# A change to a kernel

A Trainium2 kernel in raw Bass. Each change is traced through the code before it is run; then its result is given, and at the end why.

## The inputs

From the reference program:

~~~python
D_MODEL = 1024
BATCH = 1
SEQ = 1024
DEPTH = 2
DEC_BATCH = 8
DEC_SEQ = 1
PAST_LEN = 256
PAGE_SIZE = 128
N_A_LAYERS = DEPTH // 2
N_B_LAYERS = DEPTH - N_A_LAYERS
HG_HEADS = 8
HG_DK = D_MODEL // HG_HEADS
HG_DV = D_MODEL // HG_HEADS
CHUNK = 64
DA_HEADS = 4
DA_HEAD_DIM = D_MODEL // (2 * DA_HEADS)
Q_BLOCK = 128
N_BUCKETS = 32
MAX_DISTANCE = 128
D_FF = ((-(-8 * D_MODEL // 3)) + 255) // 256 * 256
EPS = 1e-6
kernel_name = 'yoco_hgrn2_diffattn_decode_step'
_drawn_inputs = setup_inputs
def setup_inputs(seed: int = 0) -> dict:
    key = jax.random.key(seed)
    ks = jax.random.split(key, 26)
    n_pages = PAST_LEN // PAGE_SIZE
    n_used = DEC_BATCH * n_pages
    n_pool = n_used + max(1, n_used // 4)
    f32 = jnp.float32
    def nrm(k, shape, scale):
        return jax.random.normal(k, shape, f32) * scale
    def gain(k, shape):
        return 1.0 + 0.02 * jax.random.normal(k, shape, f32)
    kv_shape = (n_pool, PAGE_SIZE, DA_HEADS, 2 * DA_HEAD_DIM)
    page_table = jax.random.permutation(ks[5], n_pool)[:n_used].reshape(DEC_BATCH, n_pages).astype(jnp.int32)
    return {
        'x_prompt': nrm(ks[0], (BATCH, SEQ, D_MODEL), 1.0),
        'x_sample': nrm(ks[1], (DEC_BATCH, DEC_SEQ, D_MODEL), 1.0),
        'cache_k': nrm(ks[2], kv_shape, 1.0),
        'cache_v': nrm(ks[3], kv_shape, 1.0),
        'state_hgrn': nrm(ks[4], (N_A_LAYERS, DEC_BATCH, HG_HEADS, HG_DK, HG_DV), 0.3),
        'page_table': page_table,
        'w_in_a': nrm(ks[6], (N_A_LAYERS, D_MODEL, 4 * D_MODEL), D_MODEL ** -0.5),
        'lower_bound': nrm(ks[7], (N_A_LAYERS + 1, D_MODEL), 0.1),
        'gnorm_a': gain(ks[8], (N_A_LAYERS, D_MODEL)),
        'w_out_a': nrm(ks[9], (N_A_LAYERS, D_MODEL, D_MODEL), D_MODEL ** -0.5),
        'w_q_b': nrm(ks[10], (N_B_LAYERS, D_MODEL, D_MODEL), D_MODEL ** -0.5),
        'lambda_q1': nrm(ks[11], (N_B_LAYERS, DA_HEAD_DIM), 0.1),
        'lambda_k1': nrm(ks[12], (N_B_LAYERS, DA_HEAD_DIM), 0.1),
        'lambda_q2': nrm(ks[13], (N_B_LAYERS, DA_HEAD_DIM), 0.1),
        'lambda_k2': nrm(ks[14], (N_B_LAYERS, DA_HEAD_DIM), 0.1),
        'subln_b': gain(ks[15], (N_B_LAYERS, 2 * DA_HEAD_DIM)),
        'w_out_b': nrm(ks[16], (N_B_LAYERS, D_MODEL, D_MODEL), D_MODEL ** -0.5),
        'kv_norm': gain(ks[17], (D_MODEL,)),
        'w_kv': nrm(ks[18], (D_MODEL, 2 * D_MODEL), D_MODEL ** -0.5),
        'rel_bias': nrm(ks[19], (N_BUCKETS, DA_HEADS), 0.5),
        'norm_mix': gain(ks[20], (DEPTH, D_MODEL)),
        'norm_ffn': gain(ks[21], (DEPTH, D_MODEL)),
        'w_gate_up': nrm(ks[22], (DEPTH, D_MODEL, 2 * D_FF), D_MODEL ** -0.5),
        'w_down': nrm(ks[23], (DEPTH, D_FF, D_MODEL), D_FF ** -0.5),
        'norm_final': gain(ks[24], (D_MODEL,)),
    }
def setup_inputs(seed=0):
    import zlib
    import numpy as np
    out = dict(_drawn_inputs(seed))
    spreads = {}
    factors = {'gnorm_a': 4.17,
     'lambda_q2': 64.0,
     'lambda_k2': 29.721,
     'subln_b': 28.805,
     'kv_norm': 2.875,
     'norm_ffn': 2.76,
     'norm_final': 7.886,
     'lambda_q1': 2.81}
    for name, (base, spread) in spreads.items():
        noise = np.random.default_rng([zlib.crc32(name.encode()), seed]).standard_normal(out[name].shape)
        drawn = base * np.exp(spread * noise) if base else spread * noise
        out[name] = __import__('jax').numpy.asarray(drawn.astype(out[name].dtype))
    for name, factor in factors.items():
        out[name] = (out[name] * factor).astype(out[name].dtype)
    return out
~~~

## The kernel

This version passes the check below. Parts that the changes do not touch are left out, as marked.

~~~python
import math
from contextlib import ExitStack
import numpy as np
import concourse.bass as bass
from concourse import mybir
F32 = mybir.dt.float32
F32R = mybir.dt.float32r
BF16 = mybir.dt.bfloat16
I32 = mybir.dt.int32
U16 = mybir.dt.uint16
ALU = mybir.AluOpType
ACT = mybir.ActivationFunctionType
AX = mybir.AxisListType.X
P = 128
D = 1024
C = D // P
SEQ = 1024
NB = SEQ // P
DEC = 8
T = SEQ + DEC
# ... lines 21 to 25 left out
AH = 4
PAST = 256
PAGE = 128
NPG = PAST // PAGE
# ... lines 30 to 51 left out
def build(nc, i, o):
    ctx = ExitStack()
    with ctx:
# ... lines 55 to 64 left out
        X = place("resid", [P, C, T])
# ... lines 66 to 71 left out
        WST = place("w_stage", [P, SLAB])
# ... lines 73 to 105 left out
        def sem(name):
            return ctx.enter_context(nc.semaphore(name))
# ... lines 108 to 137 left out
        hg_p_full = sem("hg_p_full")
        hg_spread_done = sem("hg_spread_done")
        hg_s_ready = sem("hg_s_ready")
        hg_vt_full = sem("hg_vt_full")
        hg_vt_ready = sem("hg_vt_ready")
        hg_kst_full = sem("hg_kst_full")
        hg_kst_ready = sem("hg_kst_ready")
        hg_kv_full = sem("hg_kv_full")
        hg_state_ready = sem("hg_state_ready")
        hg_state_out = sem("hg_state_out")
        hg_o_full = sem("hg_o_full")
        hg_o_copied = sem("hg_o_copied")
        hg_vb_full = sem("hg_vb_full")
        s0_in = sem("s0_in")
        hg_s0f = sem("hg_s0f")
        hg_s1_ready = sem("hg_s1_ready")
        s1_out = sem("s1_out")
        hg_os_full = sem("hg_os_full")
        hg_os_copied = sem("hg_os_copied")
        hg_osq = sem("hg_osq")
        hg_on_full = sem("hg_on_full")
        hg_oln = sem("hg_oln")
        hg_ors = sem("hg_ors")
        hg_on = sem("hg_on")
        hg_head_done = sem("hg_head_done")
        hg_o_out = sem("hg_o_out")
        woa_full = sem("woa_full")
        woa_free = sem("woa_free")
        q_full = sem("q_full")
        q_free = sem("q_free")
        q_sample = sem("q_sample")
        kv_full = sem("kv_full")
        kv_free = sem("kv_free")
        kv_turned = sem("kv_turned")
        kv_rows = sem("kv_rows")
        k_out = [sem(f"k_out{s}") for s in range(2)]
        v_out = [sem(f"v_out{s}") for s in range(2)]
        new_turned = sem("new_turned")
        new_rows = sem("new_rows")
        new_out = sem("new_out")
        d_halves = sem("d_halves")
        d_pe, d_act, d_dve = sem("d_pe"), sem("d_act"), sem("d_dve")
        D_PE = {"logit_full": 1, "bias_full": 2, "a_full": 3, "o_full": 4, "ss_full": 5}
        D_ACT = {"bias": 1, "exp": 2, "at": 3, "rows": 4, "sq": 5, "ss": 6, "rstd": 7, "hi": 9, "squares": 10}
        D_DVE = {"rel": 1, "prod": 2, "max": 3, "weights": 4, "diag": 5, "a": 6, "o": 7, "ss_sum": 8, "scaled": 9, "split": 10}
        wob_full = sem("wob_full")
        wob_free = sem("wob_free")
        ffn_gscaled = sem("ffn_gscaled")
        ffn_uscaled = sem("ffn_uscaled")
        late_ss_full = sem("late_ss_full")
        late_ln = sem("late_ln")
        late_rs = sem("late_rs")
        fin_ready = sem("fin_ready")
        fin_ss_full = sem("fin_ss_full")
        fin_ln = sem("fin_ln")
        fin_rs = sem("fin_rs")
        at_s_full = sem("at_s_full")
        at_av_full = sem("at_av_full")
        at_turned = sem("at_turned")
        at_ot_turned = sem("at_ot_turned")
        rel_in = sem("rel_in")
        rel_ready = sem("rel_ready")
        dist_full = sem("dist_full")
        bias_ready = sem("bias_ready")
        at_logits = sem("at_logits")
        at_a = sem("at_a")
        at_at = sem("at_at")
        at_ot = sem("at_ot")
        at_o = sem("at_o")
        c31_in = sem("c31_in")
        dist_ready = sem("dist_ready")
        bias_dma = sem("bias_dma")
        at_max = sem("at_max")
        at_exp = sem("at_exp")
        at_ms = sem("at_ms")
        at_var = sem("at_var")
        at_ln = sem("at_ln")
        at_scaled = sem("at_scaled")
        at_rstd = sem("at_rstd")
        at_small = sem("at_small")
# ... lines 218 to 225 stand in the diff
        v_scaled = sem("v_scaled")
        v_summed = sem("v_summed")
        d_rel_in = sem("d_rel_in")
        pt_in = sem("pt_in")
        pv_full = sem("pv_full")
        pg_scored = sem("pg_scored")
        k_page_in = [sem(f"k_page_in{s}") for s in range(2)]
        v_page_in = [sem(f"v_page_in{s}") for s in range(4)]
        xs_in = sem("xs_in")
        const_step = sem("const_step")
        consts = sem("consts")
        vec_in = sem("vec_in")
        vec_full = sem("vec_full")
        lam_full = sem("lam_full")
        ys_full = sem("ys_full")
        vec_ready = sem("vec_ready")
        vec_exp = sem("vec_exp")
        vec_step = sem("vec_step")
        chunk_in = [sem(f"chunk_in{c}") for c in range(C)]
        io_full = [sem(f"io_full{s}") for s in range(2)]
        io_copied = [sem(f"io_copied{s}") for s in range(2)]
        y_out = [sem(f"y_out{s}") for s in range(2)]
        OPENED = 1
        def vec(n):
            return CT[:, 8 * n:8 * n + 8]
        G_MIX0, G_MIX1, G_FFN0, G_FFN1, G_KV, G_FIN, G_GN, LB0, LB1 = range(9)
        SUBLN = 72
        def tile(t):
            return slice(t * TS, (t + 1) * TS)
        def rows_tile(t):
            return slice(384 * t, min(T, 384 * (t + 1)))
        S_HG, S_WOA, S_F0 = 0, 16, 21
        EARLY = 6
        S_Q = S_F0 + 3 * NPAIR
        S_KV, S_WOB, S_F1 = S_Q + 4, S_Q + 12, S_Q + 18
        NSLAB = S_F1 + 3 * NPAIR
        IN_ORDER = (0, 3, 1, 2)
        w = [arena]
        def part(name, shape, dt=F32):
            t = at(name, shape, dt, w[0])
            w[0] += int(np.prod(shape[1:])) * (2 if dt == BF16 else 4)
            assert w[0] <= arena + 65536
            return t
        xs = part("x_stage", [P, NB, D])
        xss = part("x_stage_sample", [DEC, D])
        w[0] = arena
        Q = [part(f"hg_q{s}", [P, T]) for s in range(2)]
        K = [part(f"hg_k{s}", [P, T]) for s in range(2)]
        G = [part(f"hg_gate{s}", [P, T]) for s in range(2)]
        F = part("hg_f", [P, T])
        V = part("hg_v", [P, T])
        O = part("hg_o", [P, T])
        assert w[0] >= arena + (NB + 1) * D * 4
        VT = part("v_tok", [P, NB, P])
        SA = part("hg_scores", [P, SEQ])
        HKT = part("k_tok", [P, NB, P])
        ST = part("hg_states", [P, NB, P])
        S0 = part("state_sample", [P, DEC, P])
        TOT = [None] + [part(f"block_decay{l}", [P, SEQ >> l]) for l in range(1, NL + 1)]
        lmask = [part(f"level_mask{l}", [P, P // 2], BF16) for l in range(NL)]
        dmask = part("diagonal_mask", [P, P], BF16)
        SQN = 6
        SQ = at("squares", [P, SQN, T], F32, arena + 65536 - SQN * T * 4)
        w[0] = arena
        HH = [part(f"h_hi{s}", [P, 2, T], F32R) for s in range(2)]
        HL = [part(f"h_lo{s}", [P, 2, T], F32R) for s in range(2)]
        SIL = part("silu_gate", [P, T])
        w[0] = arena
        KTB, VTOK = [], []
        for s in range(2):
            KTB.append(part(f"k_feat{s}", [P, 2, T]))
            VTOK.append(part(f"v_rows{s}", [P, NB, 256]))
        VF = [part(f"v_feat{c}", [P, 384]) for c in range(2)]
        TKS = [part(f"k_rows{s}", [P, 3, P]) for s in range(2)]
        PB = part("probs", [P, 3, SEQ])
        AT = part("a_tok", [P, NB, P])
        BT = part("near_bias", [P, AH, 256])
        OSQ = part("o_square", [P, 256])
        QA = at("q_all", [P, C, T], F32, x_at)
        pb_at = arena + 16512 + 16384 + 3072 + 3072
# ... lines 306 to 309 left out
        KPG = [[at(f"k_page{g}", [P, D], F32, arena + g * 4096) for g in range(NPG)], [WST[:, g * D:(g + 1) * D] for g in range(NPG)]]
        KPAIR = (0, 1, 0, 1, 0, 1, 0, 0)
        QBC = [at(f"d_q_all{s}", [P, D], F32, arena + 8192 + s * 4096) for s in range(2)]
# ... lines 313 to 323 left out
        STS = part("d_scores_tok", [P, 2, 64])
# ... lines 325 to 345 left out
        SQF = at("squares_b", [P, 3, SEQ], F32, arena + 52224)
# ... lines 347 to 367 left out
        SCORES_MID = {1: 0, 2: 2, 3: 4, 4: 6, 5: 7}
        SCORES_END = {1: 1, 2: 3, 3: 5}
        LAST = (AH - 1) * NB
        EARLY_ROWS = 6
# ... lines 372 to 382 left out
        def block_span(b):
            return slice(b * P, T if b == NB - 1 else (b + 1) * P)
        @block.sync
        def _(sp):
            def slab(n, parts):
                sp.wait_ge(w_split, n + OPENED)
                for dst, src in parts:
                    sp.dma_start(dst, src).then_inc(w_staged, 16)
# ... lines 391 to 450 left out
            def page(cache, dst, signal, b, g):
                pid = sp.value_load(PT[0:1, 2 * b + g:2 * b + g + 1], min_val=0, max_val=i["cache_k"].shape[0] - 1)
                sp.dma_start(dst[:], cache[bass.ds(pid, 1)].squeeze(0)).then_inc(signal, 16)
            def query(b):
                sp.dma_start(QBC[b % 2][:], bass.AP(q_rows.tensor, b * D, [[0, P], [1, D]])).then_inc(dq_in[b % 2], 16)
# ... lines 456 to 463 left out
            def k_pages(b):
                pair = KPAIR[b]
                users = [u for u in range(b) if KPAIR[u] == pair]
                if users:
                    sp.wait_ge(pg_scored, users[-1] + 1 + OPENED)
                page(kc, KPG[pair][0], k_page_in[pair], b, 0)
                if users:
                    sp.wait_ge(d_halves, users[-1] + 1)
                page(kc, KPG[pair][1], k_page_in[pair], b, 1)
# ... lines 473 to 476 left out
            for b in range(1, DEC):
                k_pages(b)
                if b + 1 < DEC and b:
                    sp.wait_ge(pg_scored, b + OPENED)
                    query(b + 1)
                if b == 6:
                    sp.wait_ge(d_halves, 6)
# ... lines 484 to 490 left out
            sp.wait_ge(pg_scored, DEC + OPENED)
            sp.wait_ge(d_halves, DEC)
# ... lines 493 to 511 left out
        def _(pool):
# ... lines 513 to 539 left out
            def split(n, cols=SLAB, gain=None):
# ... lines 541 to 557 left out
                quarter = cols // 4
                parts = [slice(u * quarter, (u + 1) * quarter) for u in range(4)]
# ... lines 560 to 591 left out
        def _(pe):
# ... lines 593 to 631 left out
            def retire(signal, done):
                pe.wait_ge(signal, done)
                pe.sem_inc(w_used, 1)
            def ffn(ph, n0):
                F = 0 if ph == "f0" else 2 * NPAIR
# ... lines 637 to 731 left out
            def hg_diagonal(h):
# ... lines 733 to 735 left out
                for c in range(NB):
                    cs = slice(c * P, (c + 1) * P)
# ... lines 738 to 777 left out
            def hg_output(h):
                pe.wait_ge(hg_s_ready, (h + 1) * (NL + 1))
                for c in range(NB):
                    dst, cs = PS[:, 3 + c // 4, (c % 4) * P:(c % 4 + 1) * P], slice(c * P, (c + 1) * P)
                    last = pe.matmul(dst, VT[:, c, :], SA[:, cs], start=True, stop=(c == 0))
                    if c:
                        pe.wait_ge(hg_state_ready, h * NB + c)
                        last = pe.matmul(dst, ST[:, c - 1, :], Q[h % 2][:, cs], start=False, stop=True)
# ... lines 786 to 905 left out
            def kv_group(g):
# ... lines 907 to 916 left out
                cols = rows_tile(t)
                for k in range(C):
                    last = split_product(PS[:, g % 2, 0:cols.stop - cols.start], wh[:, k, u % 2, :], wl[:, k, u % 2, :],
                                         XH[:, k, cols], XL[:, k, cols], k == 0, k == C - 1)
# ... lines 921 to 1020 left out
            def d_logits():
                pe.wait_ge(pg_scored, DEC + OPENED)
                pe.wait_ge(d_halves, DEC)
                for g in range(NPG):
                    pe.transpose(PS[0:64, 3, g * P:(g + 1) * P], STS[:, g, :], ident[:])
# ... lines 1026 to 1058 left out
            def wob_group(w):
                s, m, t = WOB_TILES[w]
                n, cols = S_WOB + s, rows_tile(t)
# ... lines 1062 to 1074 left out
                for k in range(C):
                    last = split_product(PS[:, w % 3, 0:cols.stop - cols.start], wh[:, k, m % 2, :], wl[:, k, m % 2, :],
                                         XH[:, k, cols], XL[:, k, cols], k == 0, k == C - 1)
# ... lines 1078 to 1110 left out
            for b in range(NB + 1):
                dst, span = PS[0:P if b < NB else DEC, 3, b:b + 1], slice(b * P, min(T, (b + 1) * P))
                pe.matmul(dst, RS[:, span], ones[:, 0:1], start=True, stop=False)
                last = pe.matmul(dst, SQ[:, (C - 1) % SQN, span], ones[:, 0:1], start=False, stop=True)
# ... lines 1115 to 1123 left out
        def _(act):
# ... lines 1125 to 1137 left out
            for b in range(NB):
                act.wait_ge(chunk_in[b], 16)
                a.activation(XH32[:, b, 0:SEQ], xs[:, b, :], ACT.Square, accum_out=frs[:, b:b + 1]).then_inc(x_squared, 1)
            act.wait_ge(xs_in, 16)
            a.activation(XL32[0:DEC, 0, 0:SEQ], xss[:], ACT.Square, accum_out=frs[0:DEC, NB:NB + 1]).then_inc(x_squared, 1)
# ... lines 1143 to 1166 left out
            def finish_projection(ph, norm_ph, gain):
                for m in range(C):
# ... lines 1169 to 1171 left out
                    a.activation(XH[:, m, :], X[:, m, :], ACT.Copy, scale=vec(gain)[:, m:m + 1]).then_inc(hi_ready, 1)
                    square(norm_ph, m)
            def finish_last():
                for m in range(C):
                    act.wait_ge(ffn_down_free, m * 3 + (2 * NPAIR * 12 + 24 * (NPAIR - 1) + 5))
                    square("fin", m)
                    a.activation(XL32[:, m, :], X[:, m, :], ACT.Copy, scale=vec(G_FIN)[:, m:m + 1]).then_inc(fin_ready, 1)
# ... lines 1179 to 1193 left out
            def hg_evacuate(h, q):
# ... lines 1195 to 1207 left out
                dst, func = ((Q[h % 2], ACT.Silu), (G[h % 2], ACT.Silu), (F, ACT.Sigmoid), (V, ACT.Copy))[r]
                act.wait_ge(hg_full, h * 12 + q + 1)
                a.activation(dst[:, tile(t)], PS[:, t, 0:TS], func).then_inc(hg_free, 1)
# ... lines 1211 to 1295 left out
            def ffn(ph):
                F = 0 if ph == "f0" else 2 * NPAIR
# ... lines 1298 to 1312 left out
            ffn("f0")
            finish_first()
            late_norm("kv")
            act.dma_start(OH[:], i["distance_onehots"]).then_inc(rel_in, 16)
            act.dma_start(RBX[0:NBUCKET, :], i["rel_bias"]).then_inc(rel_in, 16)
            act.wait_ge(dist_ready, 1)
            act.dma_start(dist_rows, DR[:]).then_inc(bias_dma, 16)
            act.wait_ge(bias_dma, 16)
            act.dma_start(HK[:], bass.AP(dist_rows.tensor, 0, [[1, P], [384, AH], [1, 256]])).then_inc(bias_dma, 16)
            act.wait_ge(q_free, 24)
            a.copy(QS[:], QA[:, :, SEQ:T]).then_inc(q_sample, 1)
            def q_rows_out():
                act.wait_ge(dq_full, 1)
                a.copy(QR[:].rearrange("p (u n) -> p u n", u=2), PS[0:DEC, 5:7, :]).then_inc(dq_copied, 1)
                act.wait_ge(dq_copied, 1)
                act.dma_start(q_rows, QR[:]).then_inc(dq_stored, 16)
                act.dma_start(DOH[:], i["distance_onehots"][:, 384:384 + PAST + 1]).then_inc(d_rel_in, 16)
                act.dma_start(DRB[0:NBUCKET, :], i["rel_bias"]).then_inc(d_rel_in, 16)
            k_rows = o["new_k_prompt"].rearrange("a (b p) h d -> p (a b) (h d)", p=P)
            v_rows = o["new_v_prompt"].rearrange("a (b p) h d -> p (a b) (h d)", p=P)
            def kv_copy(g):
                h, r = g // 12, g % 12
                t, u = r // 4, r % 4
                count, m = 3 if t < 2 else 2, 2 * h + u % 2
                blocks = slice(3 * t, 3 * t + count)
                turned = PS[:, 2, 0:count * P].rearrange("p (b n) -> p b n", b=count)
                if u < 2:
                    kk = 6 * h + 2 * t + u
                    if kk >= 2:
                        act.wait_ge(k_out[kk % 2], 16 * (kk // 2))
                    act.wait_ge(kv_turned, g + 1)
                    a.copy(TKS[kk % 2][:, 0:count, :], turned).then_inc(kv_rows, 1)
                    act.wait_ge(kv_rows, g + 1)
                    act.dma_start(k_rows[:, blocks, m * P:(m + 1) * P], TKS[kk % 2][:, 0:count, :]).then_inc(k_out[kk % 2], 16)
                else:
                    dst = VTOK[h % 2][:, blocks, (u - 2) * P:(u - 1) * P]
                    if h >= 2:
                        act.wait_ge(v_out[h % 2], 16 * 6)
                    act.wait_ge(kv_turned, g + 1)
                    a.copy(dst, turned).then_inc(kv_rows, 1)
                    act.wait_ge(kv_rows, g + 1)
                    act.dma_start(v_rows[:, blocks, m * P:(m + 1) * P], dst).then_inc(v_out[h % 2], 16)
            def at_exps(i):
                n = i % NB
                act.wait_ge(at_max, i + 1)
                for e in range(2):
                    last = a.activation(PB[:, i % 2 + e, 0:(n + 1) * P], PB[:, i % 2 + e, 0:(n + 1) * P], ACT.Exp,
                                        bias=stat[:, i % 2, e:e + 1], accum_out=stat[:, i % 2, 2 + e:3 + e])
                last.then_inc(at_exp, 1)
            def at_copy_weights(i):
                n = i % NB
                act.wait_ge(at_turned, i + 1 + OPENED)
                act.wait_ge(at_av_full, i + OPENED)
                for u in range(n // 4 + 1):
                    k = min(4, n + 1 - 4 * u)
                    last = a.copy(AT[:, 4 * u:4 * u + k, :], PS[:, 3 + u, 0:k * P].rearrange("p (b n) -> p b n", b=k))
                last.then_inc(at_at, 1)
            def at_square(i):
                h, n = i // NB, i % NB
                act.wait_ge(at_ot, i + 1 + OPENED)
                act.wait_ge(at_var, h)
                a.activation(OSQ[:].rearrange("p (c n) -> p c n", c=2), QA[:, 2 * h:2 * h + 2, n * P:(n + 1) * P], ACT.Square,
                             scale=1.0 / 16, accum_out=ms[:, n:n + 1]).then_inc(at_ms, 1)
            def at_factor(k, cols=slice(0, NB)):
                act.wait_ge(at_var, k)
                a.activation(rfac[:, cols], rfac[:, cols], ACT.Ln).then_inc(at_ln, 1)
                act.wait_ge(at_ln, k)
                a.activation(rfac[:, cols], rfac[:, cols], ACT.Exp, scale=-0.5).then_inc(at_rstd, 1)
            def at_gain(i, bank=2, turned=0, at=0):
                h, n = i // NB, i % NB
                act.wait_ge(at_ot_turned, max(i + 1, turned) + OPENED)
                for c in range(2):
                    last = a.activation(QA[:, 2 * h + c, n * P:(n + 1) * P], PS[:, bank, at + c * P:at + (c + 1) * P],
                                        ACT.Copy, scale=lam[:, 4 + c:5 + c])
                last.then_inc(at_o, 1)
            def wob_hi(c):
                cols = slice(0, SEQ if c < 6 else EARLY_ROWS * P)
                a.copy(XH[:, c, cols], QA[:, c, cols]).then_inc(hi_ready, 1)
            def x_reload(c):
                act.wait_ge(operand_split, hi_before("wob") + c + 1)
# ... lines 1393 to 1405 stand in the diff
            kv_copy(2)
            at_exps(0)
            act.wait_ge(dq_stored, 16)
            for item in range(AH * NB):
                h, n = item // NB, item % NB
                if h and n == 1:
                    at_factor(h)
                if item == AH * NB - 1:
                    at_factor(AH, slice(0, EARLY_ROWS))
                for m in rows_a(h, n):
                    at_gain((h - 1) * NB + m)
                if item + 1 < AH * NB:
                    at_exps(item + 1)
                for g in fills(FILL_A, h, n):
                    kv_copy(g - 1)
                if h == AH - 1 and n == 5:
                    kv_copy(12 * AH - 1)
# ... lines 1423 to 1430 stand in the diff
                    kv_copy(g - 1)
                if h == AH - 1 and n in (5, 6):
                    if n == 5:
                        act.wait_ge(at_o, (AH - 1) * NB + OPENED)
# ... lines 1435 to 1442 stand in the diff
            wob_hi(6)
            wob_hi(7)
            at_square(AH * NB - 1)
            for c in range(6):
                x_reload(c)
            at_factor(AH + 1, slice(EARLY_ROWS, NB))
            act.wait_ge(k_out[0], 16 * 12)
            act.wait_ge(k_out[1], 16 * 12)
            act.wait_ge(d_pe, D_PE["bias_full"])
            a.copy(DB[:], PS[0:64, 4, 0:PAST + 1]).then_inc(d_act, 1)
            for n in range(EARLY_ROWS, NB):
                at_gain(LAST + n, bank=7, turned=AH * NB, at=256 * (n - EARLY_ROWS))
            act.wait_ge(at_o, AH * NB + OPENED)
            for c in (6, 7):
                a.copy(XH[:, c, EARLY_ROWS * P:SEQ], QA[:, c, EARLY_ROWS * P:SEQ]).then_inc(late_hi, 1)
            act.wait_ge(d_dve, D_DVE["max"])
            a.activation(DLG[:], DLG[:], ACT.Exp, bias=DST[:, 0:1], accum_out=DST[:, 1:2]).then_inc(d_act, 1)
            x_reload(6)
            x_reload(7)
            act.wait_ge(d_pe, D_PE["a_full"])
            a.copy(DAT[:], PS[:, 5, 0:P].rearrange("p (g n) -> p g n", g=NPG))
            a.copy(DAN[:], PS[:, 6, 0:64]).then_inc(d_act, 1)
            for s in range(2):
                act.wait_ge(new_turned, s + 1)
                a.copy(RWS[s][:].rearrange("p (u n) -> p u n", u=2), PS[0:DEC, 5:7, :]).then_inc(new_rows, 1)
            act.wait_ge(pv_full, DEC)
            a.copy(OR[:].rearrange("p (u n) -> p u n", u=2), PS[0:DEC, 3:5, :]).then_inc(d_act, 1)
            act.wait_ge(d_dve, D_DVE["o"])
            a.activation(DSQ[:], DO[:], ACT.Square).then_inc(d_act, 1)
            act.wait_ge(d_pe, D_PE["ss_full"])
            a.copy(DSQ[:].rearrange("p c b -> p (c b)"), PS[:, 3, 0:64]).then_inc(d_act, 1)
            act.wait_ge(d_dve, D_DVE["ss_sum"])
            a.activation(DRS[:], DRS[:], ACT.Ln, bias=epst[:], scale=1.0 / 256).then_inc(d_act, 1)
            act.wait_ge(d_act, D_ACT["rstd"])
            a.activation(DRS[:], DRS[:], ACT.Exp, scale=-0.5).then_inc(d_act, 1)
            act.wait_ge(d_dve, D_DVE["scaled"])
            a.copy(XH[:, :, SEQ:T], DG[:]).then_inc(d_act, 1)
            act.wait_ge(new_rows, 2)
            act.dma_start(o["new_k_sample"].rearrange("b a h d -> (b a) (h d)"), RWS[0][:]).then_inc(new_out, 16)
            act.dma_start(o["new_v_sample"].rearrange("b a h d -> (b a) (h d)"), RWS[1][:]).then_inc(new_out, 16)
            act.wait_ge(new_out, 32)
            for j in range(C):
                act.wait_ge(wob_free, 16 + j + 1)
                if j > 3:
                    act.wait_ge(norm_acc, nth("ffn1") * (C - 1) + j - 3)
                dst = SQF[:, (j - 1) % 3, :] if j else PS[:, 6:8, :].rearrange("p u n -> p (u n)")
                a.activation(dst, X[:, (j + 4) % C, 0:SEQ], ACT.Square).then_inc(norm_sq, 1)
            a.activation(SQS[:], X[:, :, SEQ:T], ACT.Square).then_inc(d_act, 1)
            for m in range(C):
                a.activation(XH[:, m, :], X[:, m, :], ACT.Copy, scale=vec(G_FFN1)[:, m:m + 1]).then_inc(hi_ready, 1)
            late_norm("ffn1")
            ffn("f1")
            finish_last()
            a.activation(lnt[:], epst[:], ACT.Ln)
            act.wait_ge(fin_ss_full, 1)
            a.activation(frs[:, 0:NB], PS[:, 3, 0:NB], ACT.Ln, bias=epst[:], scale=1.0 / D)
            a.activation(frs[0:DEC, NB:NB + 1], PS[0:DEC, 3, NB:NB + 1], ACT.Ln, bias=epst[0:DEC, :], scale=1.0 / D).then_inc(fin_ln, 1)
            act.wait_ge(fin_ln, 1)
            a.activation(frs[:, 0:NB], frs[:, 0:NB], ACT.Exp, scale=-0.5)
            a.activation(frs[0:DEC, NB:NB + 1], frs[0:DEC, NB:NB + 1], ACT.Exp, scale=-0.5).then_inc(fin_rs, 1)
            act.wait_ge(fin_rs, 1)
            for b in range(NB):
                act.wait_ge(io_full[0], IO_BEFORE[0] + b + 1)
                a.activation(YT[b][:, 0:512], PS[:, 4 + b % 2, :], ACT.Copy, scale=frs[:, b:b + 1]).then_inc(io_copied[0], 1)
            act.wait_ge(ys_full, 1)
            a.activation(YS[:], PS[0:DEC, 0:2, :].rearrange("p u n -> p (u n)"), ACT.Copy, scale=frs[0:DEC, NB:NB + 1]).then_inc(io_copied[0], 1)
        @block.vector
        def _(dve):
            v = nc.vector
            for signal in (at_logits, at_ot, pg_scored):
                dve.sem_inc(signal, 1)
            k = [0]
            def step(ins):
                k[0] += 1
                ins.then_inc(vec_step, 1)
                dve.wait_ge(vec_step, k[0])
            for b in range(NB):
                dve.wait_ge(io_full[0], b + 1)
                pair = 2 * (b % 3)
                v.tensor_copy(X[:, :, b * P:(b + 1) * P],
# ... lines 1523 to 1553 left out
            step(v.tensor_tensor(tmp8[:, 8:16], tmp8[:, 0:8], tmp8[:, 16:24], ALU.add))
            step(v.reciprocal(tmp8[:, 8:16], tmp8[:, 8:16]))
            step(v.tensor_tensor(lbv[:], tmp8[:, 0:8], tmp8[:, 8:16], ALU.mult))
            v.tensor_scalar(oml[:], lbv[:], -1.0, 1.0, ALU.mult, ALU.add).then_inc(lb_ready, 1)
            dve.wait_ge(vec_exp, 2)
            step(v.tensor_tensor(lam[:, 2:3], lam[:, 0:1], lam[:, 1:2], ALU.subtract))
            step(v.tensor_scalar(lam[:, 3:4], lam[:, 2:3], -1.0, -LAM_INIT, ALU.mult, ALU.add))
            dve.wait_ge(consts, 2)
            def sum_square(ph, c):
# ... lines 1563 to 1565 left out
                v.tensor_tensor(RS[:], SQ[:, 0, :] if c == 1 else RS[:], SQ[:, c % SQN, :], ALU.add).then_inc(norm_acc, 1)
# ... lines 1567 to 1569 left out
            def out_add(first, count, full, free):
                for g in range(first, first + count):
                    m, t = g // 3, g % 3
                    dve.wait_ge(full, g + 1)
                    v.tensor_tensor(X[:, m, tile(t)], X[:, m, tile(t)], PS[:, t, 0:TS], ALU.add).then_inc(free, 1)
# ... lines 1575 to 1578 left out
            def finish_projection(ph, norm_ph, gain):
                base = groups_before(ph)
                for m in range(C):
                    for t in range(NT):
                        q = NT * m + t
                        dve.wait_ge(proj_full, base + q + 1 + OPENED)
                        v.tensor_tensor(X[:, m, tile(t)], X[:, m, tile(t)], PS[:, q % 6, 0:TS], ALU.add).then_inc(proj_free, 1)
# ... lines 1586 to 1624 left out
            def hg_sample(h, b):
                dve.wait_ge(hg_vb_full, h + 1)
                dve.wait_ge(hg_s0f, h + 1)
                v.scalar_tensor_tensor(out=S0[:, b, :], in0=PS[:, 5 + b // 4, (b % 4) * P:(b % 4 + 1) * P],
                                       scalar=K[h % 2][:, SEQ + b:SEQ + b + 1], in1=S0[:, b, :], op0=ALU.mult,
                                       op1=ALU.add).then_inc(hg_s1_ready, 1)
            def hg_state(h, c):
# ... lines 1632 to 1637 left out
                else:
                    dve.wait_ge(hg_tot, (h + 1) * NL)
                    dve.wait_ge(hg_state_ready, h * NB + c)
                    v.scalar_tensor_tensor(out=ST[:, c, :], in0=ST[:, c - 1, :], scalar=TOT[NL][:, c:c + 1], in1=kv,
                                           op0=ALU.mult, op1=ALU.add).then_inc(hg_state_ready, 1)
# ... lines 1643 to 1686 left out
            def ffn(ph):
                F = 0 if ph == "f0" else 2 * NPAIR
# ... lines 1689 to 1703 left out
                def add_pair(p, norm_ph=None, rest=None):
                    dve.wait_ge(ffn_down_free, p * 24 + (F * 12 + 2))
                    for m in range(C):
                        for t in range(NT):
                            q = 3 * m + t
                            dve.wait_ge(ffn_down_full, p * 24 + (F * 12 + q + 1) + OPENED)
                            v.tensor_tensor(X[:, m, tile(t)], X[:, m, tile(t)], PS[:, 6 + q % 2, 0:TS],
                                            ALU.add).then_inc(ffn_down_free, 1)
# ... lines 1712 to 1750 left out
            v.tensor_copy(BT[:], HK[:, :, ::-1]).then_inc(bias_ready, 1)
            for g in range(18, 24):
                q_take(g)
            dve.wait_ge(bias_ready, 1)
            dve.wait_ge(c31_in, 16)
            def kv_take(g):
                h, r = g // 12, g % 12
                t, u = r // 4, r % 4
                cols, m = rows_tile(t), 2 * h + u % 2
                count = min(SEQ, cols.stop) - cols.start
                dve.wait_ge(kv_full, g + 1)
                if u < 2:
                    dst = KTB[h % 2][:, u, cols.start:cols.start + count]
                else:
                    dst = VF[u - 2][:, 0:count]
                    if g >= 4:
                        dve.wait_ge(kv_turned, g - 3)
                if t == 2:
                    v.tensor_tensor((KS, VSF)[u // 2][:, m, :], PS[:, g % 2, count:count + DEC], RS[:, SEQ:T], ALU.mult)
                v.tensor_tensor(dst, PS[:, g % 2, 0:count], RS[:, cols.start:cols.start + count], ALU.mult).then_inc(kv_free, 1)
            both = PS[:, 3:7, :].rearrange("p (c b) n -> p c (b n)", c=2)
            def at_logit(i):
                h, n = i // NB, i % NB
                width, near = (n + 1) * P, max(0, (n - 1) * P)
                pb = PB[:, i % 2:i % 2 + 2, :]
                dve.wait_ge(at_s_full, i + 1 + OPENED)
                dve.wait_ge(at_turned, i - 1 + OPENED)
                dve.wait_ge(at_a, i)
                if near:
                    v.tensor_scalar(pb[:, :, 0:near], both[:, :, 0:near], SCALE, c31[:, h:h + 1], ALU.mult, ALU.add)
                for e in range(2):
                    last = v.scalar_tensor_tensor(out=pb[:, e, near:width], in0=both[:, e, near:width], scalar=SCALE,
                                                  in1=BT[:, h, 256 - (width - near):256], op0=ALU.mult, op1=ALU.add)
                last.then_inc(at_logits, 1)
                dve.wait_ge(at_logits, i + 1 + OPENED)
                v.tensor_reduce(stat[:, i % 2, 0:2], pb[:, :, 0:width], AX, ALU.max, negate=True).then_inc(at_max, 1)
            def at_weights(i):
                h, n = i // NB, i % NB
                st = stat[:, i % 2, :]
                e0, e1 = i % 2, 1 - i % 2
                dve.wait_ge(at_exp, i + 1)
                v.reciprocal(st[:, 4:5], st[:, 2 + e1:3 + e1]).then_inc(at_small, 1)
                v.tensor_scalar(s0e[:, h, n:n + 1], st[:, 2 + e0:3 + e0], st[:, 2 + e0:3 + e0], EPS, ALU.mult, ALU.mult)
                dve.wait_ge(at_small, 2 * i + 1)
                v.tensor_scalar(st[:, 5:6], st[:, 4:5], st[:, 2 + e0:3 + e0], lam[:, 3:4], ALU.mult, ALU.mult).then_inc(at_small, 1)
                dve.wait_ge(at_small, 2 * i + 2)
                p0, p1 = PB[:, 2 * (i % 2), 0:(n + 1) * P], PB[:, 1, 0:(n + 1) * P]
                v.scalar_tensor_tensor(out=p0, in0=p1, scalar=st[:, 5:6], in1=p0, op0=ALU.mult, op1=ALU.add).then_inc(at_a, 1)
            def o_rows(i):
                return QA[:, i // NB * 2:i // NB * 2 + 2, i % NB * P:(i % NB + 1) * P]
            def at_rows(i):
                dve.wait_ge(at_av_full, i + 1 + OPENED)
                v.tensor_copy(o_rows(i), PS[:, 7, 0:256].rearrange("p (c n) -> p c n", c=2)).then_inc(at_ot, 1)
            def at_variance(h, cols=slice(0, NB)):
                dve.wait_ge(at_ms, (h - 1) * NB + cols.stop)
                v.tensor_tensor(rfac[:, cols], ms[:, cols], s0e[:, h - 1, cols], ALU.add).then_inc(at_var, 1)
            def at_scale(i):
                dve.wait_ge(at_rstd, i // NB + 1 + (i >= LAST + EARLY_ROWS))
                v.tensor_scalar(o_rows(i), o_rows(i), rfac[:, i % NB:i % NB + 1], None, ALU.mult).then_inc(at_scaled, 1)
            def wob_rest(c):
                cols = slice(0, SEQ if c < 6 else EARLY_ROWS * P)
                dve.wait_ge(hi_ready, hi_before("wob") + c + 1)
                v.tensor_tensor(XL[:, c, cols], QA[:, c, cols], XH[:, c, cols], ALU.subtract).then_inc(operand_split, 1)
            def rows(ap, c):
                return ap.rearrange("p (h c) b -> p c h b", c=2)[:, c]
            def d_prepare():
                dve.wait_ge(d_rel_in, 32)
                v.memset(DRB[NBUCKET:NBUCKET + 1, :], 1.0)
                step(v.memset(DST[:], 1.0))
                for c in range(2):
                    last = v.tensor_copy(DRX[:, c], DRB[:].unsqueeze(2).to_broadcast([NBUCKET + 1, AH, DEC]))
                last.then_inc(d_dve, 1)
                step(v.tensor_copy(DST[32:64, 3:4], lam[32:64, 3:4]))
                dve.wait_ge(q_sample, 1)
                dve.wait_ge(kv_free, 12 * AH)
                for c in range(2):
                    last = v.tensor_tensor(DPR[:].rearrange("p (c h b) -> p c h b", c=2, h=AH)[:, c],
                                           rows(QS[:], c), rows(KS[:], c), ALU.mult)
                last.then_inc(d_dve, 1)
            def page_scores(b):
# ... lines 1831 to 1842 stand in the diff
            at_weights(0)
            for item in range(AH * NB):
                h, n = item // NB, item % NB
                if item + 1 < AH * NB:
                    at_logit(item + 1)
                for g in fills(FILL_A, h, n):
                    kv_take(g)
                if item:
                    at_rows(item - 1)
                if h and n == 0:
                    at_variance(h)
                if h == AH - 1 and n in SCORES_MID:
                    page_scores(SCORES_MID[n])
                if item + 1 < AH * NB:
                    at_weights(item + 1)
                for g in fills(FILL_B, h, n):
                    kv_take(g)
                if 0 < n < NB - 1:
                    for m in rows_a(h, n + 1) + rows_b(h, n + 1):
                        at_scale((h - 1) * NB + m)
                if item == AH * NB - 2:
                    at_variance(AH, slice(0, EARLY_ROWS))
                    for c in range(3):
                        wob_rest(c)
                if h == AH - 1 and n in SCORES_END:
                    page_scores(SCORES_END[n])
                if h == AH - 1 and n == 5:
                    d_prepare()
            for n in range(EARLY_ROWS):
                at_scale(LAST + n)
            for c in range(3, C):
                wob_rest(c)
            at_rows(AH * NB - 1)
            at_variance(AH, slice(EARLY_ROWS, NB))
            def page_values(b):
                slot = VPG[b % 4]
                dve.wait_ge(v_page_in[b % 4], 32 * (b // 4 + 1))
                for h in range(AH):
                    part = slice(256 * h, 256 * (h + 1))
                    last = v.tensor_scalar(slot[0][:, part], slot[0][:, part], DAS[:, 0, h * DEC + b:h * DEC + b + 1], None, ALU.mult)
                last.then_inc(v_scaled, 1)
                dve.wait_ge(v_scaled, b + 1)
                for h in range(AH):
                    part = slice(256 * h, 256 * (h + 1))
                    last = v.scalar_tensor_tensor(out=slot[0][:, part], in0=slot[1][:, part],
                                                  scalar=DAS[:, 1, h * DEC + b:h * DEC + b + 1], in1=slot[0][:, part],
                                                  op0=ALU.mult, op1=ALU.add)
                last.then_inc(v_summed, 1)
            def wob_add(w):
                _, m, t = WOB_TILES[w]
                cols = rows_tile(t)
                dve.wait_ge(wob_full, w + 1)
                dve.wait_ge(chunk_in[m], 48 if m < C - 1 else 32)
                v.tensor_tensor(X[:, m, cols], X[:, m, cols], PS[:, w % 3, 0:cols.stop - cols.start], ALU.add).then_inc(wob_free, 1)
            for n in range(EARLY_ROWS, NB):
                at_scale(LAST + n)
            dve.wait_ge(d_pe, D_PE["logit_full"])
            dve.wait_ge(d_act, D_ACT["bias"])
            step(v.scalar_tensor_tensor(out=DLG[:], in0=PS[0:64, 3, 0:PAST + 1], scalar=SCALE, in1=DB[:],
                                        op0=ALU.mult, op1=ALU.add))
            v.tensor_reduce(DST[:, 0:1], DLG[:], AX, ALU.max, negate=True).then_inc(d_dve, 1)
            dve.wait_ge(d_act, D_ACT["exp"])
            step(v.reciprocal(DST[:, 2:3], DST[:, 1:2]))
            v.tensor_scalar(DLG[:], DLG[:], DST[:, 2:3], DST[:, 3:4], ALU.mult, ALU.mult).then_inc(d_dve, 1)
            dve.wait_ge(d_dve, D_DVE["weights"])
            v.tensor_scalar(DDG[:], ident[0:64, 0:64], DLG[:, PAST:PAST + 1], None, ALU.mult).then_inc(d_dve, 1)
            wob_add(0)
            for c in (6, 7):
                dve.wait_ge(late_hi, c - 5)
                v.tensor_tensor(XL[:, c, EARLY_ROWS * P:SEQ], QA[:, c, EARLY_ROWS * P:SEQ], XH[:, c, EARLY_ROWS * P:SEQ],
                                ALU.subtract).then_inc(late_split, 1)
            wob_add(1)
            dve.wait_ge(d_act, D_ACT["at"])
            v.tensor_tensor(DAS[:], DAT[:, :, 0:32], DAT[:, :, 32:64], ALU.add)
            v.tensor_tensor(DANS[:], DAN[:, 0:32], DAN[:, 32:64], ALU.add).then_inc(d_dve, 1)
            dve.wait_ge(d_dve, D_DVE["a"])
            own = DANS[:].rearrange("p (h b) -> p h b", h=AH)
            for c in range(2):
                last = v.tensor_tensor(rows(DT1[:], c), rows(VSF[:], c), own, ALU.mult)
            step(last)
# ... lines 1923 to 1928 left out
            v.tensor_tensor(DO[:].rearrange("p c b -> p (c b)"), DT1[:].rearrange("p c b -> p (c b)"), PS[:, 7, 0:64],
                            ALU.add).then_inc(d_dve, 1)
            wob_add(12)
            dve.wait_ge(d_act, D_ACT["ss"])
            v.tensor_tensor(DRS[:], rows(DSQ[:], 0), rows(DSQ[:], 1), ALU.add).then_inc(d_dve, 1)
# ... lines 1934 to 1944 left out
            def sum_prompt(c):
                dve.wait_ge(norm_sq, nth("ffn1") * C + c + 1)
                dve.wait_ge(norm_acc, nth("ffn1") * (C - 1) + c - 1)
                v.tensor_tensor(total if c + 1 < C else RS[:, 0:SEQ], total, SQF[:, (c - 1) % 3, :], ALU.add).then_inc(norm_acc, 1)
# ... lines 1949 to 1953 left out
            v.tensor_reduce(RS[:, SEQ:T], SQS[:].rearrange("p c b -> p b c"), AX, ALU.add)
# ... lines 1955 to 1986 left out
~~~

## The check

Each version is built for the chip and then run in the instruction-level simulator with its race detector on. The run must end, and the outputs must be finite and agree with the reference within bounds. A version can fail by a data race, a semaphore race, a deadlock, NaN or inf, wrong values, a read of memory that it has not written, or a refusal by the build. The simulator fills memory that was never written with NaN and refuses most reads of bytes that still belong to an earlier tile. The race detector takes semaphore waits and drains, with what follows from them, as order. Queue order serves between TensorE's matmuls and transposes, except in the row-tile case below; on another engine it does not order a compute instruction's write after an earlier compute instruction's read, whatever the distance. It also counts as data races, when nothing orders them, two engines on one PSUM bank and 32-partition quadrant, reads included; two matmuls from different row tiles of one tiling mode into one bank and quadrant; and two Pool instructions in which different Q7 cores both read or both write the same 16 partitions, the cores being counted from each operand's start partition. A wait on an engine's compute instruction covers its earlier compute instructions. Most reads of SBUF or PSUM bytes last written under another tensor's name are refused, padding included.

## Change 1, to the kernel above

~~~diff
--- before.py
+++ after.py
@@ -218,8 +218,6 @@
         late_hi = sem("late_hi")
         late_split = sem("late_split")
         dq_full = sem("dq_full")
-        d_products = sem("d_products")
-        d_product = sem("d_product")
         dq_copied = sem("dq_copied")
         dq_stored = sem("dq_stored")
         dq_in = [sem(f"dq_in{s}") for s in range(2)]
@@ -1393,13 +1391,6 @@
                 if c >= 6:
                     act.wait_ge(late_split, c - 5)
                 act.dma_start(X[:, c, :], x_spill[:, c * T:(c + 1) * T]).then_inc(chunk_in[c], 16)
-            def d_half(b):
-                act.wait_ge(d_products, b + 1)
-                for m in range(C):
-                    r = m % 2 * 32 + m // 2 * DEC + b
-                    part = KPG[KPAIR[b]][1][:, m * P:(m + 1) * P]
-                    last = a.activation(part, part, ACT.Copy, accum_out=STS[:, 1, r:r + 1])
-                last.then_inc(d_halves, 1)
             kv_copy(0)
             q_rows_out()
             kv_copy(1)
@@ -1423,8 +1414,6 @@
                 if item:
                     at_square(item - 1)
                 at_copy_weights(item)
-                if h == AH - 1 and n in SCORES_MID:
-                    d_half(SCORES_MID[n])
                 for m in rows_b(h, n):
                     at_gain((h - 1) * NB + m)
                 for g in fills(FILL_B, h, n):
@@ -1435,8 +1424,6 @@
                         act.wait_ge(kv_full, 12 * AH)
                     for c in range(3 * (n - 5), 3 * (n - 4)):
                         wob_hi(c)
-                if h == AH - 1 and n in SCORES_END:
-                    d_half(SCORES_END[n])
             for n in range(EARLY_ROWS):
                 at_gain(LAST + n, bank=n % 3)
             act.wait_ge(at_o, LAST + EARLY_ROWS + OPENED)
@@ -1831,12 +1818,12 @@
                 pages, pair = KPG[KPAIR[b]], KPAIR[b]
                 dve.wait_ge(k_page_in[pair], 32 * (KPAIR[:b].count(pair) + 1))
                 dve.wait_ge(dq_in[b % 2], 16 * (b // 2 + 1))
-                for g in (1, 0):
-                    last = v.tensor_tensor(pages[g][:], pages[g][:], QBC[b % 2][:], ALU.mult)
-                    last.then_inc(d_products if g else d_product, 1)
-                dve.wait_ge(d_product, b + 1)
-                dst = STS[:, 0, :].rearrange("p (c h b) -> p h c b", c=2, h=AH)[:, :, :, b]
-                v.tensor_reduce(dst, pages[0][:].rearrange("p (h c n) -> p h c n", h=AH, c=2), AX, ALU.add).then_inc(pg_scored, 1)
+                for g, done in ((1, d_halves), (0, pg_scored)):
+                    for m in range(C):
+                        r, cols = m % 2 * 32 + m // 2 * DEC + b, slice(m * P, (m + 1) * P)
+                        last = v.scalar_tensor_tensor(out=pages[g][:, cols], in0=pages[g][:, cols], scalar=1.0, in1=QBC[b % 2][:, cols],
+                                                      op0=ALU.mult, op1=ALU.mult, accum_out=STS[:, g, r:r + 1])
+                    last.then_inc(done, 1)
             for g in range(4):
                 kv_take(g)
             at_logit(0)
~~~

### Trace

1. The hunks, in order.
 - Hunk 1 drops the semaphores `d_products` and `d_product`.
 - Hunk 2 drops `d_half` on the scalar engine: its wait on `d_products`, its in-place Copy over page 1, its accumulator writes to `STS[:, 1, r]`, and its increment of `d_halves`.
 - Hunks 3 and 4 drop the calls of `d_half` at `SCORES_MID` and `SCORES_END`.
 - Hunk 5 rewrites `page_scores(b)`. Sixteen `scalar_tensor_tensor` instructions replace two full-width products and a reduce. They write `pages[g][:, cols]` in place and `STS[:, g, r]` through `accum_out`. `d_halves` is raised after g=1 and `pg_scored` after g=0.

2. Removed names. The printed uses of `d_products` and `d_product` were in `d_half` and `page_scores`, and both are gone. `d_halves` is still used by SP (`users[-1] + 1`, 6, `DEC`) and by PE (`DEC`), so it needs eight increments. The vector engine calls `page_scores` at items 25 to 29:
 - n=1: b=0 (MID), b=1 (END)
 - n=2: b=2, b=3
 - n=3: b=4, b=5
 - n=4: b=6
 - n=5: b=7

 That is 0 to 7 in order, one `d_halves` increment each, final value 8. `pg_scored` starts at 1 from `dve.sem_inc(signal, 1)` and ends at 9 = `DEC + OPENED`. Both counts agree.

3. Could different increments meet one wait? `d_halves` is now raised by the vector engine alone, one per b in program order, and `last` is the eighth instruction of its group. `pg_scored` has the same single source. A wait on an engine's compute instruction covers its earlier compute instructions, so m=0..6 are included. No semaphore race follows.

4. Index mapping. The old reduce split a page as `(h c n)` and stored at `c h b`, that is c*32 + h*8 + b. The new r is `m % 2 * 32 + m // 2 * DEC + b` with m = 2h + c, which is the same.
 - b=0: m=0 gives 0, m=1 gives 32, m=2 gives 8, m=7 gives 56.
 - b=3: m=5 gives 32+16+3 = 51.
 - b=7: m=7 gives 63.

 Eight m times eight b fill all 64 columns of each g. g=1 used this formula in `d_half` already. Every byte PE transposes from `STS[:, g, :]` is written under that name.

5. Operand legality. `in0` is a float32 page slice [128,128], `in1` the matching `QBC` slice, and the scalar is an immediate, as in `at_logit`, which passes `scalar=SCALE`. Both inputs are in SBUF from partition 0, so the different-quadrant hang named in the Trainium skill's VectorE page cannot arise. `accum_out` targets [128,1] of float32 `STS`. `KPG[1]` entries are slices of `WST`, and the removed code also sliced the second of them as `[:, m * P:(m + 1) * P]`.

6. What does `accum_out` hold, given `op1=ALU.mult`? The needed value is the sum of 128 products. If the accumulator followed op1, it would hold their product and the logits would be wrong. The printed code uses `accum_out` on ScalarE only, where it adds. The Trainium skill says that a VectorE op may also write out its accumulator, and that there is a per-partition accumulator for fused reduction, but it does not say which operation folds it for this instruction. Nothing printed shows a product fold. A sum over the result is the ordinary reading of a dot-product form, and this remains a residual doubt.

7. Hazards inside the vector queue. Take b=0, g=1: m=0 reads and writes columns 0:128, m=1 128:256, up to m=7 896:1024. No later instruction reads an earlier one's output. `QBC` is only read. Each instruction writes its own `STS` column. The in-place operand coincides exactly with `out`. The old code needed a wait between product and reduce because the reduce read the product. That consumer no longer exists, so dropping `dve.wait_ge(d_product, b + 1)` leaves nothing open.

8. Reuse of key pages by DMA. `KPAIR` gives pair 0 to b=0,2,4,6,7 and pair 1 to b=1,3,5.
 - b=2: page 0 waits `pg_scored` >= 0+1+1 = 2, the end of g=0 for b=0. Page 1 waits `d_halves` >= 1, the end of g=1 for b=0.
 - b=7: users[-1] is 6, so the waits are 8 and 7, each met by `page_scores(6)`.

 Each page's final access is the vector instruction whose group raises that semaphore. Since g=1 goes first, `pg_scored` also covers page 1. Loading in turn is awaited by `k_page_in[pair]` at 32, 64 and so on, two DMAs of 16 each, and the same pair's next DMAs are issued only after its last user has finished.

9. Reuse of the query rows. `query(b + 1)` waits `pg_scored >= b + OPENED`. For b=1, `query(2)` overwrites `QBC[0]` after value 2, the end of `page_scores(0)`. For b=6, `query(7)` overwrites `QBC[1]` after value 7, the end of `page_scores(5)`. `pg_scored` comes from the last of all sixteen instructions, so both groups' reads of `QBC` are covered.

10. Freeing pages at b=6. `sp.wait_ge(d_halves, 6)` now means only that g=1 of b=5 is done. Could page 0 of pair 1 still be in use? SP has just waited `pg_scored >= 7`, which is the end of g=0 for b=5. Both halves are free. After the loop, 9 and 8 free pair 0 and both query slots.

11. Ordering lost with the scalar engine. `d_halves` no longer carries ScalarE progress to SP and PE. Before `page_scores(7)` the vector engine runs `at_rows(28)`, which waits `at_av_full` for item 28, and at item 28 `at_weights(29)` waits `at_exp >= 30`. Much ScalarE progress therefore still passes through. Lines 484 to 490 and 493 to 511 and the `VPG` addresses are left out, so whether any value load leaned on ScalarE cannot be settled. For the printed buffers, the final accesses are the vector engine's.

12. ScalarE after losing its wait on `d_products`. `wob_hi` is preceded by `at_o` and `kv_full`, `at_gain` by `at_ot_turned`, `at_exps` by `at_max`, `at_copy_weights` by `at_turned` and `at_av_full`, and `x_reload` by `operand_split`. Each has its own wait, and none relied on a page score.

13. PE. `d_logits` waits 9 and 8 before it transposes `STS`, so all 128 accumulator columns are covered. Its target, bank 3, is still read by `at_copy_weights` of items 30 and 31. The removed scalar work ended at item 29, so `d_halves` never protected those reads.

14. Deadlock. `page_scores(b)` needs pages and queries whose SP waits name at most `page_scores(b-1)`: `k_pages(7)` needs b=6, and `query(7)` needs b=5. ScalarE no longer enters the chain. No cycle appears among the printed waits.

15. Weighing. Indices, counts, page reuse and query reuse close. The riskiest new access is the `accum_out` write to `STS[:, 1, r]`, now by the vector engine. `pe.wait_ge(d_halves, DEC)` orders it before its reader, and the page-1 overwrite is closed by `sp.wait_ge(d_halves, users[-1] + 1)`. The remaining doubts are the accumulator's fold and the unseen value-page lines, in that order. The forecast is that the version passes.

Verdict before the run: it passes the check (chance of passing: 84 in 100).

### Result

The version passed the check. It also gave the right result on a Trainium2 chip.

## Why change 1 passed

A near version failed with a data race:

~~~text
RaceCondition: Single-core race (core 0)
WRITE(d_q_all0_136) without proper synchronization with prior op READ(d_q_all0_136) which is DVE instruction #1379, but this WRITE is only synchronized with DVE instructions through #1378. The current op is SDMA packets on HWDGE queue of SP (qSPDynamicHW) engines 0,1,2,3,4,5,6,7,8,9,10,11,12,13,14,15 (#153 on engine 0).
[cut]
~~~

From that version to this one:

~~~diff
--- before.py
+++ after.py
@@ -1819,5 +1819,5 @@
                 dve.wait_ge(k_page_in[pair], 32 * (KPAIR[:b].count(pair) + 1))
                 dve.wait_ge(dq_in[b % 2], 16 * (b // 2 + 1))
-                for g, done in ((0, pg_scored), (1, d_halves)):
+                for g, done in ((1, d_halves), (0, pg_scored)):
                     for m in range(C):
                         r, cols = m % 2 * 32 + m // 2 * DEC + b, slice(m * P, (m + 1) * P)
~~~

The place most easily broken is the reuse of `QBC`. `query(b + 1)` starts a DMA into `QBC[(b + 1) % 2]`, last read by `page_scores(b - 1)`, and SP's wait before it is `sp.wait_ge(pg_scored, b + OPENED)`. Both page groups read that buffer, so `pg_scored` must rise after both. The order `((1, d_halves), (0, pg_scored))` puts the increment on the last of the sixteen instructions. For b=1 the value 2 then covers all sixteen reads of `page_scores(0)`.

The near version ran g=0 first, so `pg_scored` rose with eight g=1 reads still to come. Its message fits: the SP write to `d_q_all0` is ordered only through DVE #1378, likely the last g=0 product, while #1379, likely the first g=1 product, still reads the buffer. `d_halves` came later, but `query` does not wait on it.

The deciding rule comes from the check and the message: a wait on an engine's compute instruction covers that instruction and its engine's earlier compute instructions, never later ones. Before the change, both full-width products preceded the reduce that raised `pg_scored`, which gave the same cover. Page 1 is reloaded behind `d_halves`, page 0 behind `pg_scored`, so each page also keeps its own guard.

The trace in hindsight. The forecast was right. Step 9 decided it: `pg_scored` "comes from the last of all sixteen instructions", which is exactly what the near version lacks. Step 8's remark that g=1 goes first points to the same ordering.

The counts hold: eight `d_halves`, `pg_scored` ending at 9, and 64 columns for each g. The accumulator doubt in step 6 rested on the ordinary reading of the instruction; the right values in the simulator and on the chip settle it as a sum here. Step 11 left the value-page lines open because they are not printed; the passing run shows no race there in this check.

To carry over. When a reduction is split into groups that share an operand buffer, check that the semaphore guarding that buffer's reload rises on the last group to read it, and not merely on the group whose own page is finished.
